# A change to a kernel

A Trainium2 kernel in raw Bass. Each change is traced through the code before it is run; then its result is given, and at the end why.

## The inputs

From the reference program:

~~~python
D_MODEL = 1024
BATCH = 1
SEQ = 256
DEPTH = 2
CHUNK = 64
Q_BLOCK = 128
EPS = 1e-6
N_MOD = 6
MLA_HEADS = 8
MLA_NOPE = 64
MLA_ROPE = 32
MLA_V = 64
Q_LORA = 256
KV_LORA = 128
ROPE_BASE = 10000.0
SB_HEADS = 8
SB_HEAD_DIM = 64
MLA_WIDTH = MLA_HEADS * MLA_V
SB_WIDTH = SB_HEADS * SB_HEAD_DIM
MIX_WIDTH = MLA_WIDTH + SB_WIDTH
IN_COLS = Q_LORA + KV_LORA + MLA_ROPE + 3 * SB_WIDTH
SPLIT_POINTS = (Q_LORA, Q_LORA + KV_LORA, Q_LORA + KV_LORA + MLA_ROPE,
                Q_LORA + KV_LORA + MLA_ROPE + SB_WIDTH,
                Q_LORA + KV_LORA + MLA_ROPE + 2 * SB_WIDTH)
D_FF = 2560
N_EXPERTS = 8
TOP_K = 2
D_FF_EXPERT = 3584
N_DENSE = (DEPTH + 1) // 2
N_MOE = DEPTH // 2
kernel_name = 'hymba_mla_stickbreaking_moe_adaln_chunk_causal'
_drawn_inputs = setup_inputs
def setup_inputs(seed: int = 0) -> dict:
    key = jax.random.key(seed)
    ks = jax.random.split(key, 24)
    f32 = jnp.float32
    def nrm(k, shape, scale):
        return jax.random.normal(k, shape, f32) * scale
    def gain(k, shape):
        return 1.0 + 0.1 * jax.random.normal(k, shape, f32)
    offset = jax.random.randint(ks[2], (BATCH, 1), 0, 64) * CHUNK
    positions = (offset + jnp.arange(SEQ, dtype=jnp.int32)[None, :]).astype(jnp.int32)
    return {
        'x': nrm(ks[0], (BATCH, SEQ, D_MODEL), 1.0),
        'c': nrm(ks[1], (BATCH, D_MODEL), 1.0),
        'positions': positions,
        'w_ada': nrm(ks[3], (DEPTH, D_MODEL, N_MOD * D_MODEL), 0.5 * D_MODEL ** -0.5),
        'b_ada': nrm(ks[4], (DEPTH, N_MOD * D_MODEL), 0.02),
        'g_mix': gain(ks[5], (DEPTH, D_MODEL)),
        'g_ffn': gain(ks[6], (DEPTH, D_MODEL)),
        'w_in': nrm(ks[7], (DEPTH, D_MODEL, IN_COLS), D_MODEL ** -0.5),
        'g_q_lat': gain(ks[8], (DEPTH, Q_LORA)),
        'w_uq': nrm(ks[9], (DEPTH, Q_LORA, MLA_HEADS * (MLA_NOPE + MLA_ROPE)), Q_LORA ** -0.5),
        'g_kv_lat': gain(ks[10], (DEPTH, KV_LORA)),
        'w_ukv': nrm(ks[11], (DEPTH, KV_LORA, MLA_HEADS * (MLA_NOPE + MLA_V)), KV_LORA ** -0.5),
        'g_grp_mla': gain(ks[12], (DEPTH, MLA_WIDTH)),
        'g_grp_sb': gain(ks[13], (DEPTH, SB_WIDTH)),
        'w_out': nrm(ks[14], (DEPTH, MIX_WIDTH, D_MODEL), MIX_WIDTH ** -0.5),
        'w_ff_gate': nrm(ks[15], (N_DENSE, D_MODEL, D_FF), D_MODEL ** -0.5),
        'w_ff_up': nrm(ks[16], (N_DENSE, D_MODEL, D_FF), D_MODEL ** -0.5),
        'w_ff_down': nrm(ks[17], (N_DENSE, D_FF, D_MODEL), D_FF ** -0.5),
        'w_router': nrm(ks[18], (N_MOE, D_MODEL, N_EXPERTS), D_MODEL ** -0.5),
        'b_router': nrm(ks[19], (N_MOE, N_EXPERTS), 0.01),
        'w_ex_gate': nrm(ks[20], (N_MOE, N_EXPERTS, D_MODEL, D_FF_EXPERT), D_MODEL ** -0.5),
        'w_ex_up': nrm(ks[21], (N_MOE, N_EXPERTS, D_MODEL, D_FF_EXPERT), D_MODEL ** -0.5),
        'w_ex_down': nrm(ks[22], (N_MOE, N_EXPERTS, D_FF_EXPERT, D_MODEL), D_FF_EXPERT ** -0.5),
        'g_final': gain(ks[23], (D_MODEL,)),
    }
def setup_inputs(seed=0):
    import zlib
    import numpy as np
    out = dict(_drawn_inputs(seed))
    spreads = {}
    factors = {'g_q_lat': 3.918, 'b_router': 7.861}
    for name, (base, spread) in spreads.items():
        noise = np.random.default_rng([zlib.crc32(name.encode()), seed]).standard_normal(out[name].shape)
        drawn = base * np.exp(spread * noise) if base else spread * noise
        out[name] = __import__('jax').numpy.asarray(drawn.astype(out[name].dtype))
    for name, factor in factors.items():
        out[name] = (out[name] * factor).astype(out[name].dtype)
    return out
~~~

## The kernel

This version passes the check below. Parts that the changes do not touch are left out, as marked.

~~~python
import math
from contextlib import ExitStack
from itertools import islice
import numpy as np
import concourse.bass as bass
from concourse import mybir
ALU = mybir.AluOpType
ACT = mybir.ActivationFunctionType
AX = mybir.AxisListType
F32 = mybir.dt.float32
F32R = mybir.dt.float32r
I32 = mybir.dt.int32
U32 = mybir.dt.uint32
P = 128
# ... lines 15 to 21 left out
HALF = 64
# ... lines 23 to 28 left out
def trunk_kernel(nc, x_in, c_in, positions, w_ada, b_ada, g_mix, g_ffn, w_in, g_q_lat, w_uq, g_kv_lat,
                 w_ukv, g_grp_mla, g_grp_sb, w_out, w_ff_gate, w_ff_up, w_ff_down, w_router, b_router,
                 w_ex_gate, w_ex_up, w_ex_down, g_final, out):
    L, D, _ = w_ada.shape
    T = x_in.shape[1]
    G = T // P
    KD = D // P
# ... lines 36 to 43 left out
    FF = w_ff_gate.shape[2]
    E, FE = w_ex_gate.shape[1], w_ex_gate.shape[3]
    FC, EC = FF // 512, FE // 512
# ... lines 47 to 55 left out
        use = "pool" if (l, c) in POOL_SUMS else "dve"
        stream.append((k_rows(w_ada[l], half, c * 512, 512), 4, 512, use))
    def add_cols(name, w, c0, n):
        for half in range(2):
# ... lines 60 to 80 left out
    IN_FF = range(10, 20)
# ... lines 82 to 85 left out
    for l in range(L):
# ... lines 87 to 141 left out
        if l == 0:
            n_ff = len(stream)
            done = 2 * IN_FF.start
# ... lines 145 to 165 left out
    PAIRS = E // 2
    COLS = 6
    pair_order = []
    for c in range(EC):
        for who in "LS":
            pair_order += [(who, kind, c, half) for kind in ("gate", "up") for half in range(2)]
            if c > 0:
                pair_order += [(who, "down", c - 1, half) for half in range(2)]
    pair_order += [(who, "down", EC - 1, half) for who in "LS" for half in range(2)]
# ... lines 175 to 181 stand in the diff
    def in_blocks(v):
        return v.rearrange("p (a k q) -> p a k q", a=2, k=2)
    with ExitStack() as ctx:
        def sb(name, shape, dt=F32, where=None):
            return (where or ctx).enter_context(nc.sbuf_tensor(name, shape, dt))
        def sem(name):
            return ctx.enter_context(nc.semaphore(name))
        bank = [ctx.enter_context(nc.psum_tensor(f"bank{i}", [P, 512], F32)) for i in range(8)]
# ... lines 190 to 200 left out
        sel_s = sb("sel_s", [P, G, P], where=mixed)
        sel_ts = sb("sel_ts", [P, T], F32R, where=mixed)
        f_tok = sb("f_tok", [P, 512], where=mixed)
# ... lines 204 to 216 left out
        ident = sb("ident", [P, P])
        ones = sb("ones", [P, P])
        from_here = sb("from_here", [P, P])
        before = sb("before", [P, P])
        strict = sb("strict", [P, T])
        chunked = sb("chunked", [P, T])
        shift = sb("shift", [P, P], F32R)
        slot_no = sb("slot_no", [P, P])
        cols1 = sb("cols1", [P, P])
        cols2 = sb("cols2", [P, 32])
        mod = sb("mod", [P, L, 2, 2, KD])
# ... lines 228 to 238 left out
        wr = sb("wr", [P, KD, E])
# ... lines 240 to 270 left out
        hfn = sb("hfn", [P, KD, T], where=norm_only)
# ... lines 272 to 279 left out
        hfm = sb("hfm", [P, KD, T], where=moe)
        e_act = sb("e_act", [P, 512], where=moe)
        e_hi = sb("e_hi", [P, 4, P], F32R, where=moe)
        e_lo = sb("e_lo", [P, 4, P], F32R, where=moe)
        f_pack = sb("f_pack", [P, 4, P], F32R, where=moe)
        gs_pack = sb("gs_pack", [P, KD, P], F32R, where=moe)
        hg_hi = sb("hg_hi", [P, KD, P], F32R, where=moe)
        hg_lo = sb("hg_lo", [P, KD, P], F32R, where=moe)
        ye_hi = sb("ye_hi", [P, D], F32R, where=moe)
        ye_lo = sb("ye_lo", [P, D], F32R, where=moe)
        acc = sb("acc", [P, G, D], where=moe)
# ... lines 291 to 297 stand in the diff
        hot = sb("hot", [P, G, 2, E], where=moe)
        tw = sb("tw", [P, G, 4], where=moe)
        chosen = sb("chosen", [P, G, E], where=moe)
        comb = sb("comb", [P, G, E], where=moe)
        place = sb("place", [P, 2 * E + 1, COLS], where=moe)
        order_i = sb("order_i", [P, E], I32, where=moe)
        now = sb("now", [P, 4], where=moe)
        now_s = sb("now_s", [P, 4], where=moe)
        w_slot = sb("w_slot", [P, 2], where=moe)
# ... lines 307 to 331 left out
        h_tp = sem("h_tp"); hf_done = sem("hf_done"); h_done = sem("h_done")
# ... lines 333 to 340 left out
        pt_done = sem("pt_done"); mpv_done = sem("mpv_done"); omla_done = sem("omla_done")
# ... lines 342 to 348 stand in the diff
        fact_done = sem("fact_done"); f_tp = sem("f_tp"); fhi_done = sem("fhi_done"); flo_done = sem("flo_done")
        sell_done = sem("sell_done"); sels_done = sem("sels_done"); now_done = sem("now_done")
        ym_tp = sem("ym_tp"); ym_done = sem("ym_done")
        hgl_ready = sem("hgl_ready"); hgl_high = sem("hgl_high"); hgl_done = sem("hgl_done")
        hgs_ready = sem("hgs_ready"); hgs_high = sem("hgs_high"); hgs_done = sem("hgs_done")
        tl_ready = sem("tl_ready"); tl_done = sem("tl_done"); ts_ready = sem("ts_ready"); ts_done = sem("ts_done")
        esilu = sem("esilu"); ea_done = sem("ea_done")
# ... lines 356 to 365 left out
        ONE_LAYER = 3
# ... lines 367 to 375 left out
        def _(sp):
# ... lines 377 to 418 left out
            def load_expert_unit(n, kind, c, half, e):
                slot = n % RAW
                if kind == "down":
                    r0 = c * 512 + half * 256
                    src = w_ex_down[0, bass.ds(e, 1), r0:r0 + 256, :].rearrange("o (p k) n -> p (o k) n", p=P)
                    dst = raw[:, slot, :].rearrange("p (k n) -> p k n", k=2)
                else:
# ... lines 426 to 428 left out
                    dst = raw[:, slot, :].rearrange("p (k n) -> p k n", k=4)
                sp.dma_start(dst, src).then_inc(unit_in[slot], 16)
            def load_pair(done, of_l, of_s, first=False):
                at_s = []
                for j, (who, kind, c, half) in enumerate(pair_order):
# ... lines 434 to 438 left out
                    else:
                        sp.wait_ge(lo_done, done + (S0 + j - RAW + 1))
                    load_expert_unit(N0 + j, kind, c, half, of_l if who == "L" else at_s[0])
            sp.dma_start(final_gain[:, :], g_final.rearrange("(o d) -> o d", o=1).to_broadcast([P, D])).then_inc(final_in, 16)
# ... lines 443 to 449 stand in the diff
                load_pair(p * PU, expert_at(p * 2, 1), lambda: expert_at(p * 2 + 1, 1))
            sp.wait_ge(place_done, 1)
            more = sp.value_load(full_i[0:1, 0:1])
            with sp.If(more > P):
                with sp.Fori(0, E) as q:
                    e = expert_at(q, 0)
                    for j, (kind, c, half) in enumerate(order):
                        sp.wait_ge(lo_done, q * NU + (S0 + E * NU + j - RAW + 1))
# ... lines 458 to 463 left out
        def _(pool):
# ... lines 465 to 515 left out
            for j, n in enumerate(units_of["pool"]):
# ... lines 517 to 519 left out
                for k in range(4):
# ... lines 521 to 523 left out
                    else:
                        done = 8 * i + 4 * half + k
# ... lines 526 to 531 left out
        def _(act_e):
            own = [0]
            def link(ins):
                ins.then_inc(act_own, 1)
                own[0] += 1
                act_e.wait_ge(act_own, own[0])
            def hi(s):
# ... lines 539 to 543 left out
                act_e.activation(w_hi[:, s % SPLIT, 0:words], raw[:, n % RAW, 0:words], ACT.Copy).then_inc(hi_done, 1)
            def rstd_of(m, n):
# ... lines 546 to 553 stand in the diff
                    if shift is None:
                        act_e.activation(dst[:, k, :], src, ACT.Copy, scale=gain(k)).then_inc(hf_done, 1)
                    else:
                        act_e.activation(dst[:, k, :], src, ACT.Identity, bias=shift(k), scale=gain(k)).then_inc(hf_done, 1)
            def hi_of(n, dst, raw_at, used_at):
                act_e.wait_ge(unit_in[(N0 + n) % RAW], raw_at)
                act_e.wait_ge(split_used, used_at)
                act_e.activation(dst, raw[:, (N0 + n) % RAW, :], ACT.Copy).then_inc(hi_done, 1)
# ... lines 562 to 567 left out
            for l in range(L):
                act_e.preload_act_table_set(EXP_LN)
                m = ONE_LAYER * l
                gcol = lambda i: (lambda k, i=i: mod[:, l, i, 1, k:k + 1])
                scol = lambda i: (lambda k, i=i: mod[:, l, i, 0, k:k + 1])
# ... lines 573 to 611 left out
                def out_of_psum(i):
                    act_e.wait_ge(split_used, ends["q" if i < 2 else "k", l])
                    dst = (q_sbt if i < 2 else k_sbt)[:, 2 * (i % 2):2 * (i % 2) + 2, :]
# ... lines 615 to 661 left out
                for i in range(0, 8, 2):
                    act_e.wait_ge(qk_tp, 8 * l + i + 1)
                    dst = (q_t if i < 4 else k_t)[:, 2 * (i % 4):2 * (i % 4) + 2, :]
# ... lines 665 to 695 left out
                for i in range(2):
                    for k in range(4 * i, 4 * i + 4):
                        if k % 2 == 0:
                            act_e.wait_ge(h_tp, 4 * (m + 1) + k // 2 + 1)
                        gain = 14 + 4 * l + k if k < 4 else 22 + 4 * l + k - 4
# ... lines 701 to 724 left out
                rstd_of(4 * l + 3, G)
# ... lines 726 to 732 stand in the diff
                            hi(s); s += 1
                        if (kind, half) == ("up", 1):
                            act_e.wait_ge(split_used, ends["gate", c])
# ... lines 736 to 749 left out
            def weighted_rows():
                for i in range(2):
                    act_e.activation(ye_hi[:, i * 512:(i + 1) * 512], bank[4 + i][:, :], ACT.Copy,
                                     scale=w_slot[:, 0:1]).then_inc(yel_done, 1)
                for i in range(2):
                    act_e.activation(ys_hi[:, i * 512:(i + 1) * 512], bank[6 + i][:, :], ACT.Copy,
                                     scale=w_slot[:, 1:2]).then_inc(yes_done, 1)
# ... lines 757 to 774 stand in the diff
                    act_e.wait_ge(split_used, p * PU + (S0 + pair_at[u] + 1))
                def silu_l(c):
                    used(("L", "gate", c, 1))
                    act_e.activation(in_blocks(e_act[:, :]), by_row_pairs(bank[0][:, :]), ACT.Silu).then_inc(esilu, 1)
                def high_l(c):
                    act_e.wait_ge(e_tp, p * EC + (c + 1))
                    act_e.activation(e_hi[:, :, :], bank[1][:, :].rearrange("p (k t) -> p k t", t=P),
                                     ACT.Copy).then_inc(ehi_done, 1)
                def keep_gate(c):
                    used(("S", "gate", c, 1))
                    act_e.activation(g_low[:, :], bank[2][:, :], ACT.Copy).then_inc(gate_kept, 1)
                def keep_up(c):
                    used(("S", "up", c, 1))
                    act_e.activation(u_low[:, :], bank[3][:, :], ACT.Copy).then_inc(up_kept, 1)
                def silu_s(c):
                    act_e.wait_ge(s_added, p * EC + (c + 1))
                    act_e.activation(in_blocks(f_tok[:, :]), by_row_pairs(bank[2][:, :]), ACT.Silu).then_inc(fsilu, 1)
                for j, u in enumerate(pair_order):
                    who, kind, c, half = u
# ... lines 794 to 803 stand in the diff
                    if u == ("S", "gate", 0, 1):
# ... lines 805 to 811 left out
                    if u[0:2] == ("L", "down") and half == 0 and c < LAST:
                        silu_l(c + 1)
                        silu_s(c)
# ... lines 815 to 832 stand in the diff
            pair_hi_of(0, 3)
# ... lines 834 to 840 stand in the diff
                for i in range(2):
                    act_e.activation(ye_hi[:, i * 512:(i + 1) * 512], bank[4 + i][:, :], ACT.Copy).then_inc(x_ye, 1)
            def rest_of_expert(q):
                def used(u):
                    act_e.wait_ge(split_used, q * NU + (S0 + E * NU + at[u] + 1))
                def high_t(c):
                    act_e.wait_ge(x_tp, q * EC + (c + 1))
                    act_e.activation(e_hi[:, :, :], bank[2][:, :].rearrange("p (k t) -> p k t", t=P),
                                     ACT.Copy).then_inc(x_ehi, 1)
# ... lines 850 to 885 left out
        def _(dve):
            own = [0]
            def link(ins):
                ins.then_inc(dve_own, 1)
                own[0] += 1
                dve.wait_ge(dve_own, own[0])
# ... lines 892 to 986 left out
            for l in range(L):
# ... lines 988 to 1143 left out
                for c in range(2):
                    cs = slice(c * 512, (c + 1) * 512)
                    for g in range(G):
                        part = (probs if c == 0 else probs_t)[:, g, :]
# ... lines 1148 to 1199 left out
                dve.tensor_tensor(lo, raw[:, (N0 + n) % RAW, :], hi.bitcast(F32), ALU.subtract).then_inc(lo_done, 1)
            def pair_lo_of(p, j):
# ... lines 1202 to 1213 stand in the diff
                own[0] += 1
                ins.then_inc(dve_own, 1)
# ... lines 1216 to 1223 left out
            for g in range(G):
                for i in range(2):
                    ins = dve.tensor_scalar(hot[:, g, i, :], slot_no[:, 0:E], topf[:, g, i:i + 1], None, ALU.is_equal)
                    own[0] += 1
# ... lines 1228 to 1233 stand in the diff
            link(dve.tensor_tensor(tw[:, :, 3], tw[:, :, 1], tw[:, :, 2], ALU.mult))
            for g in range(G):
                link(dve.tensor_scalar(comb[:, g, :], hot[:, g, 0, :], tw[:, g, 2:3], None, ALU.mult))
# ... lines 1237 to 1239 left out
            by_expert = lambda t: t.rearrange("p g e -> p e g")
# ... lines 1241 to 1247 left out
            table = scratch(E, COLS)
            key = scratch(E)
            under = scratch(E - 1, E - 1)
            rank = scratch(E - 1)
            spot = scratch(E - 1)
            pick = scratch(E - 1, E - 1)
# ... lines 1254 to 1259 left out
            def select(slot, done):
                for g in range(G):
                    dve.tensor_scalar(sel[:, g, :], slot_no[:, :], slot[:, g:g + 1], None, ALU.is_equal).then_inc(done, 1)
            def select_twice(slot):
                twice = slot_no[:, 0:HALF].rearrange("p (o c) -> p o c", o=1).to_broadcast([P, 2, HALF])
# ... lines 1265 to 1274 stand in the diff
            across_row = lambda v: v.rearrange("p (o f) -> p o f", o=1).to_broadcast([P, n7, n7])
            across_col = lambda v: v.rearrange("p (e o) -> p e o", o=1).to_broadcast([P, n7, n7])
            link(dve.tensor_tensor(under, across_row(key[:, 1:E]), across_col(key[:, 1:E]), ALU.is_lt))
            link(dve.tensor_reduce(rank, under, AX.X, ALU.add))
# ... lines 1279 to 1284 stand in the diff
                ins.then_inc(dve_own, 1)
# ... lines 1286 to 1292 stand in the diff
                link(dve.tensor_scalar(place[:, E + i:2 * E:2, 0:G], place[:, i:E:2, 0:G], float(-cap), None, ALU.add))
            link(dve.memset(place[:, 2 * E, :], ABSENT))
            link(dve.tensor_copy(now[:, :], place[:, 0, 0:4]))
# ... lines 1296 to 1300 left out
            def weighted_low_rows(n):
# ... lines 1302 to 1306 left out
                for i in range(2):
                    c = slice(i * 512, (i + 1) * 512)
                    dve.wait_ge(yes_done, n * 2 + (i + 1))
                    dve.scalar_tensor_tensor(out=ys_lo[:, c], in0=bank[6 + i][:, :], scalar=w_slot[:, 1:2],
                                             in1=ys_hi[:, c].bitcast(F32), op0=ALU.mult, op1=ALU.subtract).then_inc(yls_done, 1)
# ... lines 1312 to 1318 stand in the diff
                dve.tensor_tensor(gs_pack[:, :, HALF:P], bank[3][:, :].rearrange("p (k t) -> p k t", t=HALF),
                                  gs_pack[:, :, 0:HALF].bitcast(F32), ALU.subtract).then_inc(hgs_done, 1)
            def add_rows(n):
                for i in range(4):
# ... lines 1323 to 1325 left out
                    if n == 0:
# ... lines 1327 to 1335 stand in the diff
                    dve.wait_ge(esilu, p * EC + (c + 1))
                    dve.wait_ge(split_used, p * PU + (S0 + pair_at["L", "up", c, 1] + 1))
                    dve.tensor_tensor(in_blocks(e_act[:, :]), in_blocks(e_act[:, :]), by_row_pairs(bank[1][:, :]), ALU.mult).then_inc(ea_done, 1)
                def low_l(c):
                    dve.wait_ge(ehi_done, p * EC + (c + 1))
                    dve.tensor_tensor(e_lo[:, :, :], bank[1][:, :].rearrange("p (k t) -> p k t", t=P),
                                      e_hi[:, :, :].bitcast(F32), ALU.subtract).then_inc(elo_done, 1)
                def gated_s(c):
                    dve.wait_ge(fsilu, p * EC + (c + 1))
                    dve.tensor_tensor(in_blocks(f_tok[:, :]), in_blocks(f_tok[:, :]), by_row_pairs(bank[3][:, :]),
                                      ALU.mult).then_inc(fact_done, 1)
                for j, u in enumerate(pair_order):
                    who, kind, c, half = u
# ... lines 1349 to 1358 stand in the diff
                        split_s(p)
                    if u == ("S", "up", 0, 0):
# ... lines 1361 to 1365 left out
                    if u[0:2] == ("L", "down") and half == 0 and c < LAST:
                        gated_s(c)
                    if u == ("L", "gate", 1, 1):
# ... lines 1369 to 1389 stand in the diff
            def add_sum(done):
                dve.wait_ge(gate_done, 8)
                gb = gate_f[:, :].rearrange("p (o d) -> p o d", o=1).to_broadcast([P, G, D])
                dve.tensor_tensor(acc[:, :, :], acc[:, :, :], gb, ALU.mult).then_inc(fin_acc, 1)
# ... lines 1394 to 1400 stand in the diff
            for i in range(4):
                g, half = i // 2, i % 2
                cs = slice(half * 512, (half + 1) * 512)
                dve.wait_ge(sc_ready, 4 * (PAIRS - 1) + i + 1)
                dve.tensor_tensor(acc[:, g, cs], bank[4 + i][:, :], gate_f[:, cs], ALU.mult).then_inc(acc_done, 1)
                dve.wait_ge(acc_done, 4 * (PAIRS - 1) + i + 1)
                dve.tensor_tensor(x[:, g, cs], x[:, g, cs], acc[:, g, cs], ALU.add).then_inc(fin_x, 1)
# ... lines 1408 to 1420 left out
            def rest_of_expert(q):
# ... lines 1422 to 1431 left out
                for j, u in enumerate(order):
                    kind, c, half = u
                    lo_of(j, w_hi[:, j % SPLIT, :], w_lo[:, j % SPLIT, :], q * NU + (S0 + E * NU + j + 1))
                    if u == ("gate", 0, 0):
                        for i in range(2):
                            dve.wait_ge(x_high, q * 2 + (i + 1))
                            part = slice(4 * i, 4 * i + 4)
# ... lines 1439 to 1483 left out
        def _(pe):
# ... lines 1485 to 1581 left out
            for l in range(L):
# ... lines 1583 to 1780 left out
                if l == 0:
                    for c in range(FC + 1):
# ... lines 1783 to 1789 left out
                        if c > 0:
                            pe.wait_ge(a_done, 2 * c)
                            cc = c - 1
                            for pair in range(2):
# ... lines 1794 to 1808 left out
                                            last.then_inc(quarter_done, 1)
# ... lines 1810 to 1832 stand in the diff
            mm(o(1), before[:, :], chosen[:, 1, :], start=False, stop=False, skip_group_check=True)
            mm(o(1), ones[:, :], chosen[:, 0, :], start=False, stop=True, skip_group_check=True)
            mm(o(2), ones[:, :], chosen[:, 0, :], start=False, stop=False, skip_group_check=True)
            mm(o(2), ones[:, :], chosen[:, 1, :], start=False, stop=True, skip_group_check=True).then_inc(pos_ready, 1)
            def gather_l(n, half):
# ... lines 1838 to 1844 stand in the diff
                pe.wait_ge(sels_done, n * 2 + 2)
                for k in range(KD):
                    for g in range(G):
# ... lines 1848 to 1859 stand in the diff
                pe.wait_ge(yls_done, n * 2 + 2)
                for i in range(4):
# ... lines 1862 to 1866 left out
                    mm(bank[4 + i][:, :], sel_ts[:, ts], ys_lo[:, cs], start=False, stop=True,
                       skip_group_check=True).then_inc(sc_ready, 1)
            def pair(p):
# ... lines 1870 to 1875 left out
                def into_l(kind, c, b, halves=range(2)):
                    for half in halves:
                        wh, wl = unit(("L", kind, c, half))
                        if (kind, c) == ("gate", 0):
                            pe.wait_ge(hgl_done, p * 2 + (half + 1))
                        for k in range(4):
                            kk = 4 * half + k
                            last = product(bank[b][:, :], hg_hi[:, kk, :], hg_lo[:, kk, :], wh[:, k, :], wl[:, k, :],
                                           kk == 0, kk == 7)
                        last.then_inc(split_used, 1)
                def into_s(kind, c, b):
                    for half in range(2):
# ... lines 1888 to 1890 left out
                        for k in range(4):
                            kk = 4 * half + k
                            mm(bank[b][:, :], gs_pack[:, kk, :], wh[:, k, :], start=kk == 0, stop=False, skip_group_check=True)
                            last = mm(bank[b][:, :], gs_pack[:, kk, :], wl[:, k, :], start=False, stop=kk == 7,
                                      skip_group_check=True)
                        last.then_inc(split_used, 1)
                def turn_l(c):
                    pe.wait_ge(ea_done, p * EC + (c + 1))
# ... lines 1899 to 1901 left out
                def add_s(c):
                    pe.wait_ge(gate_kept, p * EC + (c + 1))
                    pe.wait_ge(up_kept, p * EC + (c + 1))
# ... lines 1905 to 1914 stand in the diff
                        pe.wait_ge(elo_done, p * EC + (c + 1))
                        wh, wl = unit(("L", "down", c, pair_of))
# ... lines 1917 to 1923 left out
                def down_s(c):
                    for pair_of in range(2):
                        pe.wait_ge(flo_done, p * EC + (c + 1))
                        wh, wl = unit(("S", "down", c, pair_of))
                        for half in range(2):
                            for k in range(2):
# ... lines 1930 to 1933 left out
                                last = mm(bank[6 + half][:, :], f_pack[:, kk, :], wl[:, k, cs], start=False,
                                          stop=c == LAST and kk == 3, skip_group_check=True)
                        last.then_inc(split_used, 1)
# ... lines 1937 to 1946 stand in the diff
                    into_l("gate", c, 0, (1,))
                    if c == 0:
# ... lines 1949 to 1958 stand in the diff
                    else:
# ... lines 1960 to 1980 stand in the diff
                down_s(LAST)
# ... lines 1982 to 2007 left out
            def rest_of_expert(q):
# ... lines 2009 to 2032 left out
                def down(c, pair_of):
# ... lines 2034 to 2088 left out
~~~

## The check

Each version is built for the chip and then run in the instruction-level simulator with its race detector on. The run must end, and the outputs must be finite and agree with the reference within bounds. A version can fail by a data race, a semaphore race, a deadlock, NaN or inf, wrong values, a read of memory that it has not written, or a refusal by the build. The simulator fills memory that was never written with NaN and refuses most reads of bytes that still belong to an earlier tile.

## Change 1, to the kernel above

~~~diff
--- before.py
+++ after.py
@@ -175,7 +175,7 @@
     PU = len(pair_order)
     pair_at = {u: j for j, u in enumerate(pair_order)}
     LAST = EC - 1
-    SEL_L, SEL_S = 1, 2
+    SEL_L, SEL_S = 1, 3
     assert PU == 2 * NU and PU % RAW == 0
     def by_row_pairs(v):
         return v.rearrange("p (a q k) -> p a k q", a=2, k=2)
@@ -291,7 +291,6 @@
         sel = sb("sel", [P, G, P], where=moe)
         sel_t = sb("sel_t", [P, T], F32R, where=moe)
         logits = sb("logits", [P, G, E], where=moe)
-        logits_t = e_act[0:E, 0:T]
         top = sb("top", [P, G, 8], where=moe)
         topi = sb("topi", [P, G, 8], U32, where=moe)
         topf = sb("topf", [P, G, 8], where=moe)
@@ -342,7 +341,7 @@
         first_part = sem("first_part")
         quarter_done = sem("quarter_done"); x_done = sem("x_done")
         silu_done = sem("silu_done"); a_done = sem("a_done")
-        lgt_ready = sem("lgt_ready"); lgt_done = sem("lgt_done"); lg_ready = sem("lg_ready")
+        hfm_last = sem("hfm_last"); lg_ready = sem("lg_ready")
         rd_done = sem("rd_done"); re_done = sem("re_done"); ch_done = sem("ch_done"); pos_ready = sem("pos_ready")
         place_done = sem("place_done"); order_ready = sem("order_ready"); shift_ready = sem("shift_ready")
         gate_kept = sem("gate_kept"); up_kept = sem("up_kept"); s_added = sem("s_added"); fsilu = sem("fsilu")
@@ -443,7 +442,7 @@
             sp.dma_start(wr[:, :, :], w_router[0].rearrange("(k p) e -> p k e", p=P)).then_inc(router_in, 16)
             sp.dma_start(br[:, :], b_router[0:1, :].to_broadcast([P, E])).then_inc(router_in, 16)
             def expert_at(q, least):
-                sp.wait_ge(order_ready, 1)
+                sp.wait_ge(order_ready, 2)
                 return sp.value_load(order_i[0:1, bass.ds(q, 1)], min_val=least, max_val=E - 1)
             load_pair(0, 0, lambda: expert_at(1, 1), first=True)
             with sp.Fori(1, PAIRS) as p:
@@ -546,8 +545,8 @@
                 act_e.wait_ge(var_done, m + 1)
                 link(act_e.activation(rstd[:, 0:n], squares[:, 0:n], ACT.Ln))
                 act_e.activation(rstd[:, 0:n], rstd[:, 0:n], ACT.Exp, scale=-0.5).then_inc(rstd_done, 1)
-            def evacuate(m, dst, gain, shift):
-                for k in range(KD):
+            def evacuate(m, dst, gain, shift, ks=KD):
+                for k in range(ks):
                     if k % 2 == 0:
                         act_e.wait_ge(h_tp, 4 * m + k // 2 + 1)
                     src = bank[k // 2][:, (k % 2) * T:(k % 2 + 1) * T]
@@ -726,7 +725,7 @@
                 if l == 1:
                     pair_hi_of(0, 0)
                 act_e.wait_ge(mod_done, 4 * l + 4)
-                evacuate(m + 2, hfn if l == 0 else hfm, gcol(1), scol(1))
+                evacuate(m + 2, hfn if l == 0 else hfm, gcol(1), scol(1), KD if l == 0 else KD - 2)
                 if l == 0:
                     for j, (kind, c, half) in enumerate(ff_order):
                         if j >= FF_FIRST:
@@ -757,18 +756,19 @@
             def evacuate_l(n, half):
                 act_e.wait_ge(hgl_ready, n * 2 + (half + 1))
                 act_e.activation(hg_hi[:, 4 * half:4 * half + 4, :],
-                                 bank[3 * half][:, :].rearrange("p (k t) -> p k t", t=P), ACT.Copy).then_inc(hgl_high, 1)
+                                 bank[half][:, :].rearrange("p (k t) -> p k t", t=P), ACT.Copy).then_inc(hgl_high, 1)
             def evacuate_s(n):
                 act_e.wait_ge(hgs_ready, n + 1)
                 act_e.activation(gs_pack[:, :, 0:HALF], bank[3][:, :].rearrange("p (k t) -> p k t", t=HALF),
                                  ACT.Copy).then_inc(hgs_high, 1)
-            def keep_selection(i, n, ready, dst, done):
-                act_e.wait_ge(ready, n + 1)
-                act_e.activation(dst[:, :], bank[0][:, 0:T], ACT.Copy).then_inc(done, 1)
-                act_e.activation(w_slot[:, i:i + 1], bank[0][:, T:T + 1], ACT.Copy).then_inc(done, 1)
-            def high_s(n):
+            def keep_selection(i, n, g, ready, dst, done):
+                act_e.wait_ge(ready, n * 2 + (g + 1))
+                act_e.activation(dst[:, g * P:(g + 1) * P], bank[0][:, T:T + P], ACT.Copy).then_inc(done, 1)
+                if g == 0:
+                    act_e.activation(w_slot[:, i:i + 1], bank[0][:, T + P:T + P + 1], ACT.Copy).then_inc(done, 1)
+            def high_s(n, b):
                 act_e.wait_ge(f_tp, n)
-                act_e.activation(f_pack[:, :, 0:HALF], bank[2][:, :].rearrange("p (k t) -> p k t", t=P)[:, :, 0:HALF],
+                act_e.activation(f_pack[:, :, 0:HALF], bank[b][:, 0:T].rearrange("p (k t) -> p k t", t=HALF),
                                  ACT.Copy).then_inc(fhi_done, 1)
             def pair(p):
                 def used(u):
@@ -794,10 +794,9 @@
                     if p > 0 or j >= 4:
                         pair_hi_of(p, j)
                     if u == ("L", "gate", 0, 0) and p > 0:
-                        high_s(p * EC)
                         evacuate_l(p, 1)
-                    if u == ("S", "gate", c, 1) and c > 0:
-                        high_s(p * EC + c)
+                    if u == ("S", "up", c, 1) and c > 0:
+                        high_s(p * EC + c, 0)
                     if u == ("L", "up", 0, 0) and p > 0:
                         act_e.wait_ge(split_used, p * PU + S0)
                         weighted_rows()
@@ -815,18 +814,21 @@
                     if u[0:2] == ("S", "down") and half == 0 and c < LAST:
                         keep_gate(c + 1)
                         high_l(c + 1)
-                        if c + 1 == SEL_L:
-                            keep_selection(0, p, tl_ready, sel_t, tl_done)
-                        if c + 1 == SEL_S:
-                            keep_selection(1, p, ts_ready, sel_ts, ts_done)
+                        for g in range(G):
+                            if c + 1 == SEL_L + g:
+                                keep_selection(0, p, g, tl_ready, sel_t, tl_done)
+                            if c + 1 == SEL_S + g:
+                                keep_selection(1, p, g, ts_ready, sel_ts, ts_done)
                     if u[0:2] == ("L", "gate") and half == 0 and c > 1:
                         keep_up(c - 1)
                     if u == ("S", "down", LAST - 1, 1):
+                        keep_up(LAST)
+                    if u == ("S", "down", LAST, 0):
+                        silu_s(LAST)
+                    if u == ("S", "down", LAST, 1):
                         if p + 1 < PAIRS:
                             evacuate_l(p + 1, 0)
-                        keep_up(LAST)
-                    if u == ("S", "down", LAST, 1):
-                        silu_s(LAST)
+                        high_s(p * EC + (LAST + 1), 2)
             act_e.preload_act_table(ACT.Silu)
             pair_hi_of(0, 2)
             evacuate_l(0, 0)
@@ -834,7 +836,6 @@
             evacuate_l(0, 1)
             for p in range(PAIRS):
                 pair(p)
-            high_s(PAIRS * EC)
             act_e.wait_ge(split_used, S0 + E * NU)
             weighted_rows()
             def rest_rows():
@@ -1202,12 +1203,13 @@
                 i = (p * PU + j) % PAIR_SPLIT
                 lo_of(j, pair_hi[i], pair_lo[i], p * PU + (S0 + j + 1))
             pair_lo_of(0, 0)
-            pair_lo_of(0, 1)
+            dve.wait_ge(h_tp, 4 * L * ONE_LAYER)
+            for k in range(KD - 2, KD):
+                dve.tensor_scalar(hfm[:, k, :], bank[k // 2][:, (k % 2) * T:(k % 2 + 1) * T], mod[:, 1, 1, 1, k:k + 1],
+                                  mod[:, 1, 1, 0, k:k + 1], ALU.mult, ALU.add).then_inc(hfm_last, 1)
             dve.wait_ge(router_in, 32)
-            dve.wait_ge(lgt_ready, 1)
-            dve.tensor_copy(logits_t[:, :], bank[4][0:E, 0:T]).then_inc(lgt_done, 1)
             dve.wait_ge(lg_ready, 1)
-            link(dve.tensor_tensor(logits[:, :, :], bank[6][:, 0:G * E].rearrange("p (g e) -> p g e", e=E),
+            link(dve.tensor_tensor(logits[:, :, :], bank[4][:, 0:G * E].rearrange("p (g e) -> p g e", e=E),
                                    br[:, :].rearrange("p (o e) -> p o e", o=1).to_broadcast([P, G, E]), ALU.add))
             for g in range(G):
                 ins = dve.max(top[:, g, :], logits[:, g, :])
@@ -1228,6 +1230,7 @@
                     ins.then_inc(dve_own, 1)
             dve.wait_ge(dve_own, own[0])
             dve.tensor_tensor(chosen[:, :, :], hot[:, :, 0, :], hot[:, :, 1, :], ALU.add).then_inc(ch_done, 1)
+            dve.memset(order_i[:, 0:1], 0).then_inc(order_ready, 1)
             dve.wait_ge(re_done, 1)
             link(dve.tensor_scalar(tw[:, :, 2], tw[:, :, 1], 1.0, None, ALU.add))
             link(dve.reciprocal(tw[:, :, 2], tw[:, :, 2]))
@@ -1265,10 +1268,8 @@
                 for g in range(G):
                     dve.tensor_scalar(sel_s[:, g, :].rearrange("p (a c) -> p a c", a=2), twice, slot[:, g:g + 1], None,
                                       ALU.is_equal).then_inc(sels_done, 1)
+            select(table[:, 0, :], sell_done)
             link(dve.tensor_copy(table[:, :, 5], bank[5][:, 2 * E:3 * E]))
-            select(table[:, 0, :], sell_done)
-            link(dve.tensor_copy(table[:, :, 2:4], by_expert(comb[:, :, :])))
-            link(dve.tensor_copy(table[:, :, 4], slot_no[:, 0:E]))
             link(dve.scalar_tensor_tensor(out=key, in0=table[:, :, 5], scalar=float(E), in1=slot_no[:, 0:E], op0=ALU.mult,
                                           op1=ALU.add))
             n7 = E - 1
@@ -1279,6 +1280,11 @@
             link(dve.tensor_scalar(spot, rank, PAIRS - 0.5, 1.0 - E, ALU.is_ge, ALU.mult))
             link(dve.scalar_tensor_tensor(out=spot, in0=rank, scalar=2.0, in1=spot, op0=ALU.mult, op1=ALU.add))
             link(dve.tensor_tensor(pick, across_row(spot), across_col(slot_no[:, 0:n7]), ALU.is_equal))
+            link(dve.tensor_tensor(under, pick, across_row(slot_no[:, 1:E]), ALU.mult))
+            link(dve.tensor_reduce(rank, under, AX.X, ALU.add))
+            dve.tensor_copy(order_i[:, 1:E], rank).then_inc(order_ready, 1)
+            link(dve.tensor_copy(table[:, :, 2:4], by_expert(comb[:, :, :])))
+            link(dve.tensor_copy(table[:, :, 4], slot_no[:, 0:E]))
             for j in range(COLS):
                 ins = dve.tensor_tensor(parts[:, :, j, :], pick, across_row(table[:, 1:E, j]), ALU.mult)
                 own[0] += 1
@@ -1286,7 +1292,6 @@
             dve.wait_ge(dve_own, own[0])
             link(dve.tensor_reduce(place[:, 1:E, :], parts, AX.X, ALU.add))
             link(dve.tensor_copy(place[:, 0, :], table[:, 0, :]))
-            dve.tensor_copy(order_i[:, :], place[:, 0:E, 4]).then_inc(order_ready, 1)
             select_twice(place[:, 1, :])
             link(dve.tensor_copy(place[:, E:2 * E, :], place[:, 0:E, :]))
             for i, cap in enumerate((P, HALF)):
@@ -1312,7 +1317,7 @@
             def split_l(n, half):
                 dve.wait_ge(hgl_high, n * 2 + (half + 1))
                 part = slice(4 * half, 4 * half + 4)
-                dve.tensor_tensor(hg_lo[:, part, :], bank[3 * half][:, :].rearrange("p (k t) -> p k t", t=P),
+                dve.tensor_tensor(hg_lo[:, part, :], bank[half][:, :].rearrange("p (k t) -> p k t", t=P),
                                   hg_hi[:, part, :].bitcast(F32), ALU.subtract).then_inc(hgl_done, 1)
             def split_s(n):
                 dve.wait_ge(hgs_high, n + 1)
@@ -1327,9 +1332,9 @@
                         dve.tensor_copy(a, bank[4 + i][:, :]).then_inc(acc_done, 1)
                     else:
                         dve.tensor_tensor(a, bank[4 + i][:, :], a, ALU.add).then_inc(acc_done, 1)
-            def low_s(n):
+            def low_s(n, b):
                 dve.wait_ge(fhi_done, n)
-                dve.tensor_tensor(f_pack[:, :, HALF:P], bank[2][:, :].rearrange("p (k t) -> p k t", t=P)[:, :, 0:HALF],
+                dve.tensor_tensor(f_pack[:, :, HALF:P], bank[b][:, 0:T].rearrange("p (k t) -> p k t", t=HALF),
                                   f_pack[:, :, 0:HALF].bitcast(F32), ALU.subtract).then_inc(flo_done, 1)
             def pair(p):
                 def gated_l(c):
@@ -1349,10 +1354,9 @@
                     if p > 0 or j >= 2:
                         pair_lo_of(p, j)
                     if u == ("L", "gate", 0, 0) and p > 0:
-                        low_s(p * EC)
                         split_l(p, 1)
-                    if u == ("S", "gate", c, 1) and c > 0:
-                        low_s(p * EC + c)
+                    if u == ("S", "up", c, 1) and c > 0:
+                        low_s(p * EC + c, 0)
                     if u == ("L", "up", 0, 0) and p > 0:
                         weighted_low_rows(p - 1)
                     if u == ("S", "gate", 0, 1):
@@ -1369,21 +1373,24 @@
                         low_l(0)
                     if u[0:2] == ("S", "down") and half == 0 and c < LAST:
                         low_l(c + 1)
-                    if u == ("S", "down", LAST - 1, 1) and p + 1 < PAIRS:
-                        split_l(p + 1, 0)
+                    if u == ("S", "down", LAST, 0):
+                        gated_s(LAST)
                     if u == ("S", "down", LAST, 1):
-                        gated_s(LAST)
-                    if u == ("S", "up", SEL_L + 1, 0) and p + 1 < PAIRS:
-                        dve.wait_ge(tl_ready, p + 1)
+                        if p + 1 < PAIRS:
+                            split_l(p + 1, 0)
+                        low_s(p * EC + (LAST + 1), 2)
+                    if u == ("S", "up", SEL_L + 2, 0) and p + 1 < PAIRS:
+                        dve.wait_ge(tl_ready, p * 2 + 2)
                         dve.tensor_copy(now[:, :], place[:, bass.ds(p * 2 + 2, 1), 0:4]).then_inc(now_done, 1)
                         dve.wait_ge(now_done, p * 2 + 1)
                         select(now, sell_done)
-                    if u == ("S", "up", SEL_S + 1, 0) and p + 1 < PAIRS:
-                        dve.wait_ge(ts_ready, p + 1)
+                    if u == ("S", "up", SEL_S + 2, 0) and p + 1 < PAIRS:
+                        dve.wait_ge(ts_ready, p * 2 + 2)
                         dve.tensor_copy(now_s[:, :], place[:, bass.ds(p * 2 + 3, 1), 0:4]).then_inc(now_done, 1)
                         dve.wait_ge(now_done, p * 2 + 2)
                         select_twice(now_s)
             split_l(0, 0)
+            pair_lo_of(0, 1)
             split_l(0, 1)
             for p in range(PAIRS):
                 pair(p)
@@ -1394,7 +1401,6 @@
                 dve.wait_ge(fin_acc, done + 1)
                 dve.tensor_tensor(x[:, :, :], x[:, :, :], acc[:, :, :], ALU.add).then_inc(fin_acc, 1)
                 dve.wait_ge(fin_acc, done + 2)
-            low_s(PAIRS * EC)
             dve.wait_ge(acc_done, 4 * (PAIRS - 1))
             add_sum(0)
             weighted_low_rows(PAIRS - 1)
@@ -1810,23 +1816,22 @@
                                 last.then_inc(split_used, 1)
             pe.wait_ge(router_in, 32)
             pe.wait_ge(gate_done, 8)
-            pe.wait_ge(hf_done, KD * L * ONE_LAYER)
             for k in range(KD):
-                last = mm(bank[4][0:E, 0:T], wr[:, k, :], hfm[:, k, :], start=k == 0, stop=k == KD - 1)
-            last.then_inc(lgt_ready, 1)
+                if k < KD - 2:
+                    pe.wait_ge(hf_done, KD * (L * ONE_LAYER - 1) + k + 1)
+                else:
+                    pe.wait_ge(hfm_last, k - (KD - 2) + 1)
+                for g in range(G):
+                    last = mm(bank[4][:, g * E:(g + 1) * E], hfm[:, k, g * P:(g + 1) * P], wr[:, k, :],
+                              start=(k, g) == (0, 0), stop=k == KD - 1, skip_group_check=True)
+            last.then_inc(lg_ready, 1)
             def rows_of(i):
                 g, half = i // 2, i % 2
                 for k in range(4):
                     last = pe.transpose(bank[i][:, k * P:(k + 1) * P], hfm[:, 4 * half + k, g * P:(g + 1) * P], ident[:, :])
                 last.then_inc(ym_tp, 1)
-            rows_of(0)
-            rows_of(1)
-            pe.wait_ge(lgt_done, 1)
-            for g in range(G):
-                last = pe.transpose(bank[6][:, g * E:(g + 1) * E], logits_t[:, g * P:(g + 1) * P], ident[0:E, 0:E])
-            last.then_inc(lg_ready, 1)
-            rows_of(2)
-            rows_of(3)
+            for i in range(4):
+                rows_of(i)
             pe.wait_ge(ch_done, 1)
             o = lambda i: bank[5][:, i * E:(i + 1) * E]
             mm(o(0), before[:, :], chosen[:, 0, :], start=True, stop=True, skip_group_check=True)
@@ -1838,7 +1843,7 @@
                 pe.wait_ge(sell_done, n * 2 + 2)
                 for k in range(4 * half, 4 * half + 4):
                     for g in range(G):
-                        last = mm(bank[3 * half][:, (k % 4) * P:(k % 4 + 1) * P], y[:, g, k * P:(k + 1) * P], sel[:, g, :],
+                        last = mm(bank[half][:, (k % 4) * P:(k % 4 + 1) * P], y[:, g, k * P:(k + 1) * P], sel[:, g, :],
                                   start=(k % 4 == 0 and g == 0), stop=g == 1, skip_group_check=True)
                 last.then_inc(hgl_ready, 1)
             def gather_s(n):
@@ -1848,12 +1853,12 @@
                         last = mm(bank[3][:, k * HALF:(k + 1) * HALF], y[:, g, k * P:(k + 1) * P], sel_s[:, g, 0:HALF],
                                   start=(k == 0 and g == 0), stop=g == 1, skip_group_check=True)
                 last.then_inc(hgs_ready, 1)
-            def selection(by, weights, ready):
-                for g in range(G):
-                    pe.transpose(bank[0][:, g * P:(g + 1) * P], by[:, g, :], ident[:, :])
-                for g in range(G):
-                    last = mm(bank[0][:, T:T + 1], by[:, g, :], weights[:, 2 + g:3 + g], start=False, stop=g == 1,
-                              skip_group_check=True)
+            def selection(by, weights, g, ready):
+                last = pe.transpose(bank[0][:, T:T + P], by[:, g, :], ident[:, :])
+                if g == 0:
+                    for i in range(G):
+                        last = mm(bank[0][:, T + P:T + P + 1], by[:, i, :], weights[:, 2 + i:3 + i], start=False,
+                                  stop=i == 1, skip_group_check=True)
                 last.then_inc(ready, 1)
             def scatter(n):
                 pe.wait_ge(yll_done, n * 2 + 2)
@@ -1905,10 +1910,11 @@
                     for b, low in ((2, g_low), (3, u_low)):
                         last = mm(bank[b][:, :], shift[:, :], low[:, :], start=False, stop=True, skip_group_check=True)
                     last.then_inc(s_added, 1)
-                def turn_s(c):
+                def turn_s(c, b):
                     pe.wait_ge(fact_done, p * EC + (c + 1))
                     for a in range(4):
-                        last = pe.transpose(bank[2][:, a * P:(a + 1) * P], f_tok[:, a * P:(a + 1) * P], ident[:, :])
+                        last = pe.transpose(bank[b][:, a * HALF:(a + 1) * HALF], f_tok[0:HALF, a * P:(a + 1) * P],
+                                            ident[0:HALF, 0:HALF])
                     last.then_inc(f_tp, 1)
                 def down_l(c, parts=range(2)):
                     for pair_of in parts:
@@ -1937,10 +1943,11 @@
                 for c in range(EC):
                     if c > 0:
                         pe.wait_ge(esilu, p * EC + c)
-                    if c == SEL_L + 1:
-                        pe.wait_ge(tl_done, p * 2 + 2)
-                    if c == SEL_S + 1:
-                        pe.wait_ge(ts_done, p * 2 + 2)
+                    for g in range(G):
+                        if c == SEL_L + g + 1:
+                            pe.wait_ge(tl_done, p * 3 + (2 + g))
+                        if c == SEL_S + g + 1:
+                            pe.wait_ge(ts_done, p * 3 + (2 + g))
                     into_l("gate", c, 0, (0,))
                     if c > 0:
                         add_s(c - 1)
@@ -1949,10 +1956,7 @@
                         gather_s(p)
                     else:
                         pe.wait_ge(elo_done, p * EC + c)
-                    into_l("up", c, 1, (0,))
-                    if c > 0:
-                        turn_s(c - 1)
-                    into_l("up", c, 1, (1,))
+                    into_l("up", c, 1)
                     if c == 0:
                         if p > 0:
                             scatter(p - 1)
@@ -1960,21 +1964,23 @@
                         if c == 1 and p > 0:
                             pe.wait_ge(acc_done, p * 4)
                         down_l(c - 1)
-                        pe.wait_ge(flo_done, p * EC + c)
+                        pe.wait_ge(esilu, p * EC + (c + 1))
+                        turn_s(c - 1, 0)
                     into_s("gate", c, 2)
                     turn_l(c)
-                    if c == SEL_L:
-                        selection(sel, now, tl_ready)
-                    if c == SEL_S:
-                        selection(sel_s, now_s, ts_ready)
-                    if c == LAST and p + 1 < PAIRS:
-                        gather_l(p + 1, 0)
+                    for g in range(G):
+                        if c == SEL_L + g:
+                            selection(sel, now, g, tl_ready)
+                        if c == SEL_S + g:
+                            selection(sel_s, now_s, g, ts_ready)
                     into_s("up", c, 3)
                     if c > 0:
                         down_s(c - 1)
                 add_s(LAST)
+                if p + 1 < PAIRS:
+                    gather_l(p + 1, 0)
                 down_l(LAST, (0,))
-                turn_s(LAST)
+                turn_s(LAST, 2)
                 if p + 1 < PAIRS:
                     gather_l(p + 1, 1)
                 down_l(LAST, (1,))
~~~

### Trace

1. Hunks in order (G = 2, KD = 8, T = 256, EC = 7, LAST = 6, PAIRS = 4, PU = 84).
- `SEL_S` goes from 2 to 3.
- `logits_t`, `lgt_ready` and `lgt_done` go; `hfm_last` comes.
- SP waits `order_ready` 2.
- ACT `evacuate` of `hfm` stops at k = 5.
- ACT: `evacuate_l` reads `bank[half]`; `keep_selection` runs per g on `bank[0][:, 256:385]`; `high_s` reads `bank[b][:, 0:256]`; calls move.
- DVE writes `hfm[:, 6:8]` from bank 3; logits come from bank 4.
- `order_i` is written in two parts; `select` moves up.
- DVE `split_l`, `low_s`, `gated_s` follow the ACT changes; `pair_lo_of(0, 1)` moves down.
- PE: router straight into bank 4; `gather_l` into `bank[half]`; `selection` per g; `turn_s(c, b)` on 64 partitions; a `flo_done` wait is replaced by an `esilu` wait; `gather_l(p + 1, 0)` moves to the tail.

2. Router. m + 2 = 5 for l = 1, so ACT raises `hf_done` from 40 to 46, and PE waits `8*5 + k + 1` = 41..46. DVE waits `h_tp` 24, reads bank 3 (k = 6, 7), a bank ACT's `evacuate` of `hfm` no longer reads, and PE waits `hfm_last` 1, 2. The scalars `mod[:, 1, 1, 1]` and `mod[:, 1, 1, 0]` match `gcol(1)` and `scol(1)`. Both groups share bank 4 in columns 0:8 and 8:16 with `start` only at (0, 0); the Trainium skill, "PSUM — Partial Sum Buffer", gives this as a working idiom for disjoint columns. `rows_of(0..3)` rewrites banks 0 to 3 after those same waits. Earlier readers of bank 4 and other waits on `hf_done` are left out.

3. `order_i`. The memset of column 0 and the copy of columns 1:8 each add 1 and SP waits for 2, so both have landed. The new `rank` is the sum of `pick` times `slot_no[:, 1:E]`, which is what `place[:, 1:E, 4]` held. The rewrites of `under` and `rank` follow linked reads. The writer of `table[:, :, 0:2]`, read by the moved `select`, is left out.

4. Bank 1 as gather target. `gather_l(p + 1, 1)` follows `down_l(LAST, (0,))`, whose `elo_done` wait of 7p + 7 covers `low_l(6)`. The next `into_l("up", 0, 1)` follows the gate's `hgl_done` wait of 2p + 2, covering `split_l(p, 1)`. Both directions are ordered.

5. The removed `flo_done` wait before `into_s("gate", c, 2)`. For c ≥ 1 bank 2 was last read by `silu_s(c - 1)`; `turn_s(c - 1, 0)` waits `fact_done`, which follows `fsilu`. For c = 0 and p > 0 the last reader is `low_s(7p, 2)`, and `down_s(LAST)` waited `flo_done` 7p. `f_pack` is rewritten only after `f_tp`, raised by a transpose behind `down_s(c - 2)` on PE. Nothing is open here.

6. Counts. `tl_done` takes 2 at g = 0 and 1 at g = 1; PE waits 3p + 2 at c = 2 and 3p + 3 at c = 3. `ts_done` likewise at c = 4, 5. The second `tl_ready` increment comes after PE's wait on the first copy, so 2p + 1 has one source. DVE reselects at c = 3 and c = 5, both ≤ 6, after `ready` 2p + 2. `high_s` runs n = 1..6 in the loop and n = 7 at j = 83, 28 in all, as before.

7. Deadlock at the tail? j = 80, 81 are L down 6, j = 82, 83 S down 6. PE uses unit 80, then `turn_s(6, 2)` needs `silu_s(6)`, now after `pair_hi_of(82)`. `PAIR_SPLIT` is left out, but the old placement after j = 83 with unit 81 still unused forces a depth of at least 3, so these splits need unit 80 at most. `evacuate_l(p + 1, 0)` needs only the gather before unit 80. In the loop, `silu_l(c)` sits at (L, down, c − 1, 0), ahead of anything that needs `turn_s`. No cycle appears.

8. Bank 0, whole-bank writers. `turn_s(c - 1, 0)` waits `esilu` 7p + c + 1, so `silu_l(c)` has finished. The shape is 64 × 128 in, 128 × 64 out, columns 0:256, read back with `t=HALF`. The next `into_l("gate", c + 1, 0)` and `gather_l(p + 1, 0)` follow `down_s(c - 1)`, which waits `flo_done` 7p + c, hence both `high_s` and `low_s`. These close.

9. Bank 0, `selection`, at p = 0, c = 1. PE runs `turn_s(0, 0)` (`f_tp` = 1), `into_s("gate", 1, 2)`, `turn_l(1)`, then `pe.transpose(bank[0][:, T:T + P], ...)` and two matmuls into column 384. Meanwhile ACT `high_s(1, 0)` and DVE `low_s(1, 0)` read `bank[0][:, 0:T]` on all 128 partitions. What puts the selection after them?
- `selection` has no wait.
- `into_s("gate", 1, 2)` needs units (S, gate, 1, ·), split before (S, up, 1, 1), where `high_s` and `low_s` are issued.
- `turn_l(1)` waits `ea_done`; the call of `gated_l` is left out, but every printed DVE call after `low_s` is something else (`low_l`, the reselects).
- The first `fhi_done`/`flo_done` wait on PE is in `down_s(0)`, after the selection.
The reverse order is missing too: `high_s` waits `f_tp` 1 only, and `low_s` waits `fhi_done` 1 only. The columns are disjoint, but the same PSUM page states that two engines on one bank and quadrant collide whether or not the columns overlap, and that guarding goes by bank, not address. A PE write is thus unordered against an ACT read and a DVE read of bank 0.

10. The same bank once more. `keep_selection(0, 0, 0)` on ACT, at (S, down, 0, 0), waits `tl_ready` 1 and reads columns 256:385. DVE `low_s(1, 0)` may still be reading 0:256, since ACT never waits `flo_done` and PE has not waited for it before the selection; that page counts read against read as a collision. Both patterns recur at c = 1, 2, 3, 4 of every pair, 16 times. Before the change `turn_s` used bank 2, so bank 0 carried the selection alone.

11. Values. Column 384 uses `start=False` directly after a transpose into that bank; `pe.transpose`'s flag is not printed, so that point stays unsettled. `pair_lo_of(0, 1)` behind `split_l(0, 0)` waits on a gather that needs `sell_done`, already raised.

12. Weighing. Counts, shapes and byte-level orderings close on printed lines, and no cycle was found. The missing order between `selection` and the reads of `turn_s`'s result in bank 0 holds on every schedule and is first met at p = 0, c = 1. A pass would need an order from lines left out, or a check that compares bytes only. The forecast is a PSUM bank conflict on bank 0, reported as a data race.

Verdict before the run: it fails with a data race (chance of passing: 33 in 100).

### Result

The version failed with a data race.

~~~text
PsumBankConflict: PSUM bank conflict (core 0): Activation READ(bank0) and the earlier PE WRITE(bank0) both use PSUM bank 0, partitions 0-31, and nothing orders them: the earlier instruction is PE instruction #2727 and engine Activation is only synchronized with PE instructions through #2705.
Prior Instruction I-9518 :  PE Matmult out=[dt.float32@bank0_set+384:[[512, 128], [1, 1]]] in=[dt.float32@now_set+2:[[4, 128], [1, 1]], dt.float32@sel_set:[[256, 128], [1, 128]]] start_tensor_calc=False stop_tensor_calc=False tile_size=(128, 128) tile_position=(0, 0) 
Current Instruction I-2344 : ACT Activation wait:S[f_tp]>=1 out=[dt.float32r@f_pack_set:[[512, 128], [128, 4], [1, 64]]] in=[dt.float32@bank0_set:[[512, 128], [1, 256]], 0, 1, 0] func=ActivationFunctionType.Copy  update:S[fhi_done]++1
~~~

## Trying a fix

Step 9 found it: the PE Matmult into bank0+384 from now_set is the weight column of `selection` at p = 0, c = 1, and the Activation waiting `f_tp` 1 is `high_s(1, 0)`. Both calls of `selection` need `flo_done`; that also orders the reads of step 10.

~~~diff
--- before.py
+++ after.py
@@ -1971,6 +1971,8 @@
                     for g in range(G):
                         if c == SEL_L + g:
+                            pe.wait_ge(flo_done, p * EC + c)
                             selection(sel, now, g, tl_ready)
                         if c == SEL_S + g:
+                            pe.wait_ge(flo_done, p * EC + c)
                             selection(sel_s, now_s, g, ts_ready)
                     into_s("up", c, 3)
~~~

`low_s(p * EC + c, 0)` waits for `high_s`, so `flo_done` p * EC + c puts both reads of bank 0 before the selection, and `keep_selection` after them. The new risk is deadlock, but splitting (S, up, c, 1) likely needs at most the S gate units, which PE has used. The count is the one `down_s(c - 1)` already waits for. A fault hidden behind this one, in left-out lines or in values, is the remaining doubt. Chance of passing: 77 in 100.

The patched version passed the check.

The run confirms that the wait orders `selection` against the reads of `turn_s`'s result, and shows no deadlock and no wrong values; the patched version was not run on a chip. It cures the fault. It gives up an overlap: at c = 1 to 4, PE holds `selection` and the `into_s("up", c, 3)` behind it until `low_s` ends. The forecast's splitting depth was a guess at left-out lines. Placing `selection` behind `into_s("up", c, 3)`, with the same wait before it, was not tried.

## Why change 1 failed

The Trainium skill, "PSUM — Partial Sum Buffer", decides the case: two engines on one bank and quadrant collide even on disjoint columns. Before the change `turn_s` used bank 2. In bank 0, `ea_done` put the selection behind `silu_l`, and `tl_done`/`ts_done` held back the next gate write.

A chip would be harmed when the accesses overlap: that page reports `PSUM_COLLISION` and mostly wrong data for colliding reads (not run).

The trace in hindsight. Step 9 decided it, naming the reported pair. Step 10's closing words, "bank 0 carried the selection alone", are false: `into_l("gate", c, 0)`, `silu_l` and `gather_l(n, 0)` used it too. Steps 2, 3, 7 and 9 rested partly on left-out lines (earlier readers of bank 4, the `table` writer, `PAIR_SPLIT`, the `gated_l` call); step 11 left the transpose flag open. The first result shows that no left-out line orders the reported pair and that the check works by bank. The patched version, in the simulator only, bears out steps 2 to 8 and keeps the `start=False` matmul behind the transpose. Step 10's read against read was not reported; the same wait orders it, so no run tested it alone.

To carry over. When a change moves a PE output into spare columns of a PSUM bank that already has another user, check every two accesses to that bank by different engines among PE, ACT and DVE that touch the same 32-partition quadrant, reads against reads included, for an order in one direction or the other; disjoint columns give no protection.
